# A change to a kernel

A Trainium2 kernel in raw Bass for eight cores. Each change is traced through the code before it is run; then its result is given, and at the end why.

## The reference

~~~python
import jax, jax.numpy as jnp
from jax import lax
import numpy as np
D_MODEL = 1024
BATCH = 4
SEQ = 4096
DEPTH = 4
CHUNK = 64
N_MEM = 256
N_BRANCH = 4
GROUPS = 4
GROUP_W = D_MODEL // 8
MIX_W = GROUPS * GROUP_W
SHORT_K = 3
POOL_WINDOWS = (2, 4, 8, 16)
SGU_BLOCK = 128
CONF_K = 31
D_FF = 2816
XA_HEADS = 4
XA_HEAD_DIM = D_MODEL // XA_HEADS
EPS = 1e-6
IN_COLS = 3 * MIX_W + MIX_W + 2 * MIX_W + 2 * MIX_W
IN_SPLITS = (MIX_W, 2 * MIX_W, 3 * MIX_W, 4 * MIX_W, 6 * MIX_W)
kernel_name = "hybrid_gated_conv_pool_sgu_conformer_block"
def rmsnorm(x, g):
    xf = x.astype(jnp.float32)
    y = xf * lax.rsqrt(jnp.mean(xf * xf, axis=-1, keepdims=True) + EPS)
    return (y * g.astype(jnp.float32)).astype(x.dtype)
def layernorm(x, g, b):
    xf = x.astype(jnp.float32)
    mu = jnp.mean(xf, axis=-1, keepdims=True)
    var = jnp.mean(jnp.square(xf - mu), axis=-1, keepdims=True)
    y = (xf - mu) * lax.rsqrt(var + EPS)
    return (y * g.astype(jnp.float32) + b.astype(jnp.float32)).astype(x.dtype)
def causal_depthwise_conv(x, w, b):
    k, c = w.shape
    y = lax.conv_general_dilated(x, w[:, None, :].astype(x.dtype), window_strides=(1,),
                                 padding=[(k - 1, 0)],
                                 dimension_numbers=('NWC', 'WIO', 'NWC'),
                                 feature_group_count=c)
    return y + b
def swiglu(h, w1, w3, w2):
    return (jax.nn.silu(h @ w1) * (h @ w3)) @ w2
def short_conv_mixer(xa, ba, ca, w, b):
    return ba * causal_depthwise_conv(ca * xa, w, b)
def pool_mixer(p, w_grp, scale):
    bsz, s, _ = p.shape
    pg = p.reshape(bsz, s, GROUPS, GROUP_W)
    pos = jnp.arange(1, s + 1, dtype=jnp.float32)
    outs = []
    for gi, win in enumerate(POOL_WINDOWS):
        xg = pg[:, :, gi].astype(jnp.float32)
        cs = jnp.cumsum(xg, axis=1)
        lag = jnp.pad(cs, ((0, 0), (win, 0), (0, 0)))[:, :s]
        mean = (cs - lag) / jnp.minimum(pos, float(win))[None, :, None]
        outs.append(mean - xg)
    pooled = jnp.stack(outs, axis=2).astype(p.dtype)
    mixed = jnp.einsum('bsgc,gcd->bsgd', pooled, w_grp)
    return mixed.reshape(bsz, s, MIX_W) * scale
def sgu_mixer(gc, ln_g, ln_b, ws, bs):
    bsz, s, _ = gc.shape
    gc = jax.nn.gelu(gc)
    u, v = jnp.split(gc, 2, axis=-1)
    v = layernorm(v, ln_g, ln_b)
    cidx = jnp.arange(SGU_BLOCK) // CHUNK
    mask = cidx[None, :] <= cidx[:, None]
    wm = jnp.where(mask[None], ws, jnp.zeros_like(ws))
    vb = v.reshape(bsz, s // SGU_BLOCK, SGU_BLOCK, GROUPS, GROUP_W)
    mixed = jnp.einsum('gij,bnjgc->bnigc', wm, vb) + bs.T[None, None, :, :, None]
    return u * mixed.reshape(bsz, s, MIX_W)
def conformer_conv_mixer(d, w, b, ln_g, ln_b):
    a, gate = jnp.split(d, 2, axis=-1)
    y = causal_depthwise_conv(a * jax.nn.sigmoid(gate), w, b)
    return jax.nn.silu(layernorm(y, ln_g, ln_b))
def memory_cross_attention(h, mem_n, wq, wk, wv, wo):
    bsz, s, _ = h.shape
    q = (h @ wq).reshape(bsz, s, XA_HEADS, XA_HEAD_DIM)
    k = (mem_n @ wk).reshape(bsz, -1, XA_HEADS, XA_HEAD_DIM)
    v = (mem_n @ wv).reshape(bsz, -1, XA_HEADS, XA_HEAD_DIM)
    scores = jnp.einsum('bshd,bmhd->bhsm', q.astype(jnp.float32), k.astype(jnp.float32))
    probs = jax.nn.softmax(scores * (XA_HEAD_DIM ** -0.5), axis=-1).astype(v.dtype)
    o = jnp.einsum('bhsm,bmhd->bshd', probs, v).reshape(bsz, s, D_MODEL)
    return o @ wo
def setup_inputs(seed: int = 0) -> dict:
    key = jax.random.key(seed)
    ks = iter(jax.random.split(key, 64))
    L, D = DEPTH, D_MODEL
    def w(shape, fan_in):
        return jax.random.normal(next(ks), shape, jnp.float32) * (fan_in ** -0.5)
    def gain(shape):
        return 1.0 + 0.05 * jax.random.normal(next(ks), shape, jnp.float32)
    def bias(shape, s=0.02):
        return s * jax.random.normal(next(ks), shape, jnp.float32)
    return {
        'x': jax.random.normal(next(ks), (BATCH, SEQ, D), jnp.float32),
        'mem': jax.random.normal(next(ks), (BATCH, N_MEM, D), jnp.float32),
        'ffn1_pre_g': gain((L, D)),
        'ffn1_post_g': gain((L, D)),
        'ffn1_w1': w((L, D, D_FF), D),
        'ffn1_w3': w((L, D, D_FF), D),
        'ffn1_w2': w((L, D_FF, D), D_FF),
        'mix_pre_g': gain((L, D)),
        'mix_post_g': gain((L, D)),
        'w_in': w((L, D, IN_COLS), D),
        'conv_a_w': w((L, SHORT_K, MIX_W), SHORT_K),
        'conv_a_b': bias((L, MIX_W)),
        'pool_w': w((L, GROUPS, GROUP_W, GROUP_W), GROUP_W),
        'pool_scale': gain((L, MIX_W)),
        'sgu_ln_g': gain((L, MIX_W)),
        'sgu_ln_b': bias((L, MIX_W)),
        'sgu_ws': w((L, GROUPS, SGU_BLOCK, SGU_BLOCK), SGU_BLOCK),
        'sgu_b': 1.0 + bias((L, GROUPS, SGU_BLOCK), 0.05),
        'conv_d_w': w((L, CONF_K, MIX_W), CONF_K),
        'conv_d_b': bias((L, MIX_W)),
        'conv_d_ln_g': gain((L, MIX_W)),
        'conv_d_ln_b': bias((L, MIX_W)),
        'w_branch': w((L, N_BRANCH, MIX_W, D), MIX_W),
        'w_gate': w((L, D, N_BRANCH * D), D),
        'b_gate': bias((L, N_BRANCH * D)),
        'w_o': w((L, D, D), D),
        'xa_pre_g': gain((L, D)),
        'xa_post_g': gain((L, D)),
        'mem_g': gain((L, D)),
        'xa_wq': w((L, D, D), D),
        'xa_wk': w((L, D, D), D),
        'xa_wv': w((L, D, D), D),
        'xa_wo': w((L, D, D), D),
        'ffn2_pre_g': gain((L, D)),
        'ffn2_post_g': gain((L, D)),
        'ffn2_w1': w((L, D, D_FF), D),
        'ffn2_w3': w((L, D, D_FF), D),
        'ffn2_w2': w((L, D_FF, D), D_FF),
    }
def reference(x, mem, ffn1_pre_g, ffn1_post_g, ffn1_w1, ffn1_w3, ffn1_w2,
              mix_pre_g, mix_post_g, w_in, conv_a_w, conv_a_b, pool_w, pool_scale,
              sgu_ln_g, sgu_ln_b, sgu_ws, sgu_b, conv_d_w, conv_d_b, conv_d_ln_g, conv_d_ln_b,
              w_branch, w_gate, b_gate, w_o,
              xa_pre_g, xa_post_g, mem_g, xa_wq, xa_wk, xa_wv, xa_wo,
              ffn2_pre_g, ffn2_post_g, ffn2_w1, ffn2_w3, ffn2_w2):
    bsz, s, _ = x.shape
    for l in range(DEPTH):
        h = rmsnorm(x, ffn1_pre_g[l])
        x = x + 0.5 * rmsnorm(swiglu(h, ffn1_w1[l], ffn1_w3[l], ffn1_w2[l]), ffn1_post_g[l])
        h = rmsnorm(x, mix_pre_g[l])
        z = h @ w_in[l]
        xa, ba, ca, p, gc, d = jnp.split(z, IN_SPLITS, axis=-1)
        y_a = short_conv_mixer(xa, ba, ca, conv_a_w[l], conv_a_b[l]) @ w_branch[l, 0]
        y_b = pool_mixer(p, pool_w[l], pool_scale[l]) @ w_branch[l, 1]
        y_c = sgu_mixer(gc, sgu_ln_g[l], sgu_ln_b[l], sgu_ws[l], sgu_b[l]) @ w_branch[l, 2]
        y_d = conformer_conv_mixer(d, conv_d_w[l], conv_d_b[l], conv_d_ln_g[l],
                                   conv_d_ln_b[l]) @ w_branch[l, 3]
        gates = jax.nn.sigmoid(h @ w_gate[l] + b_gate[l]).reshape(bsz, s, N_BRANCH, D_MODEL)
        merged = (gates[:, :, 0] * y_a + gates[:, :, 1] * y_b
                  + gates[:, :, 2] * y_c + gates[:, :, 3] * y_d)
        x = x + rmsnorm(merged @ w_o[l], mix_post_g[l])
        h = rmsnorm(x, xa_pre_g[l])
        mem_n = rmsnorm(mem, mem_g[l])
        xa_out = memory_cross_attention(h, mem_n, xa_wq[l], xa_wk[l], xa_wv[l], xa_wo[l])
        x = x + rmsnorm(xa_out, xa_post_g[l])
        h = rmsnorm(x, ffn2_pre_g[l])
        x = x + 0.5 * rmsnorm(swiglu(h, ffn2_w1[l], ffn2_w3[l], ffn2_w2[l]), ffn2_post_g[l])
    return x
~~~

## The kernel

This version passes the check below. Parts that the changes do not touch are left out, as marked.

~~~python
import contextlib
import numpy as np
import concourse.bass as bass
import concourse.mybir as mybir
from concourse.bass_utils import run_bass_kernel_spmd
F32 = mybir.dt.float32
BF16 = mybir.dt.bfloat16
I32 = mybir.dt.int32
AF = mybir.ActivationFunctionType
ALU = mybir.AluOpType
AX = mybir.AxisListType
NCORES = 8
# ... lines 13 to 17 left out
TOK = OWN + HALO
GM = 768
NG = 3
# ... lines 21 to 26 stand in the diff
EPS = 1e-6
SLOT = 2048
NSLOT = 6
GRAN = 64
def rng(g, first):
    return max(g * GM, first), (g + 1) * GM
# ... lines 33 to 46 left out
def _items():
    it = []
    it += [(('f1_13', j), 2048) for j in range(NH)]
    it += [(('f1_2', c, h), 1408) for c in range(8) for h in range(2)]
    it += [('wsT', 512), ('poolw', 512)]
    it += [(('inD', j), 2048) for j in range(4)]
    it += [(('inCu', j), 2048) for j in range(2)]
    it += [(('inCv', j), 2048) for j in range(2)]
    it += [(('inB', j), 2048) for j in range(2)]
# ... lines 56 to 62 stand in the diff
    it += [(('f2_13', j), 2048) for j in range(NH)]
    it += [(('f2_2', c, h), 1408) for c in range(8) for h in range(2)]
    return it
# ... lines 66 to 115 left out
    def sbuf(self, name, shape, dt):
        self.space[name] = 's'
        return self.stack.enter_context(self.nc.sbuf_tensor(name, list(shape), dt))
# ... lines 119 to 225 left out
    def mm(self, groups):
        reads = []
        writes = []
        for out, pairs in groups:
            writes.append(out)
            for l, r in pairs:
                reads.append(l)
                reads.append(r)
        deps = self._deps(reads, writes)
        self._emit_waits('pe', deps)
        ins = None
        for out, pairs in groups:
            n = len(pairs)
            for i, (l, r) in enumerate(pairs):
                ins = self.nc.tensor.matmul(out, l, r, start=(i == 0), stop=(i == n - 1))
                self.nins += 1
        self.cnt['pe'] += 1
        us = sum(self.free(r) * 0.000417 + 0.0025 for _, pairs in groups for _, r in pairs)
        self.done['pe', self.cnt['pe']] = self._spend('pe', deps, us)
        ins.then_inc(self.sem['pe'], 1)
        self._record('pe', self.cnt['pe'], reads, writes)
# ... lines 247 to 277 left out
        self._emit_waits(e, {s: self.cnt[s] for s in sems if self.cnt[s] > 0})
class Side:
    def __init__(self, k):
        self.k = k
        self.tasks = []
        self.busy = False
    def start(self, gen, after=None):
        t = [gen, None, after]
        self.tasks.append(t)
        return t
    def _piece(self, t):
        was, self.busy = self.busy, True
        try:
            t[1] = next(t[0])
# ... lines 292 to 294 left out
    def _ready(self, t, slack):
        if t[1] is None:
            return True
        eng, aps = t[1]
        k = self.k
        now = k.t['pe']
        if k.at(aps) > now + (0.0 if 'p' in eng else slack):
            return False
        return not (('a' in eng and k.t['act'] > now + slack) or ('d' in eng and k.t['dve'] > now + slack))
    def tick(self, slack=0.6):
        if self.busy:
            return
        for t in list(self.tasks):
            while t in self.tasks and not (t[2] is not None and t[2] in self.tasks) and self._ready(t, slack):
                self._piece(t)
    def finish(self, t):
        if t is None:
            return
        if t in self.tasks:
            self.finish(t[2])
        while t in self.tasks:
            self._piece(t)
class Buf:
    def __init__(self, t, words):
        self.t = t
        self.words = words
    def f32(self, off, n):
        assert off % 4 == 0 and off // 4 + n <= self.words, (off, n, self.words)
        return self.t[:, off // 4:off // 4 + n]
    def bf16(self, off, n):
        assert off % 4 == 0 and n % 2 == 0 and off // 4 + n // 2 <= self.words, (off, n, self.words)
        return self.t[:, off // 4:off // 4 + n // 2].bitcast(BF16)
def build_program(nlayers=DEPTH):
# ... lines 328 to 336 left out
    with contextlib.ExitStack() as st:
        k = Ctx(nc, st)
        side = Side(k)
# ... lines 340 to 349 left out
        poolw = k.sbuf("poolws", [128, 512], BF16)
        miscc = k.sbuf("misc_s", [128, 65 + 32], F32)
        identb = k.sbuf("identb", [128, 128], BF16)
        onesD = k.sbuf("onesD", [128, 128], BF16)
        ones512 = k.sbuf("ones512", [128, 128], BF16)
        ones1 = k.sbuf("ones1", [128, 128], BF16)
        frA = k.sbuf("frA", [128, 4, 2], F32)
        frB = k.sbuf("frB", [128, 4, 16], F32)
# ... lines 358 to 366 stand in the diff
        psi = {'n': 0, 'w': 0}
        held = []
        def PS(us=1.2):
            side.tick(0.5 * us)
            while len(held) > 4 and not side.busy:
                b = held[0]
                while b in held:
                    side._piece(holder[b])
            while psi['n'] % 8 in held:
                psi['n'] += 1
            i = psi['n'] % 8
            psi['n'] += 1
            return ps[i]
        bank = {p.name: i for i, p in enumerate(ps)}
        holder = {}
        def hold(*banks):
            held.extend(bank[p.name] for p in banks)
# ... lines 384 to 386 left out
        def release(p):
            held.remove(bank[p.name])
        def col(l, name, idx):
            o = COL[name] + idx
            return colt[l % 2][:, o:o + 1]
        def aps(*xs):
            return [x for x in xs if x is not None and not isinstance(x, (int, float))]
        def act(out, in_, func, bias=None, scale=None):
            kw = {}
            if bias is not None:
                kw['bias'] = bias
            if scale is not None:
                kw['scale'] = scale
            us = 0.19 + 0.00077 * k.free(in_) + (0.09 if aps(bias, scale) else 0.0)
            if func not in (AF.Copy, AF.Identity, AF.Square):
                tab = 'e' if func in (AF.Exp, AF.Ln) else func
                us += 1.28 if tab != k.table else 0.0
                k.table = tab
# ... lines 405 to 416 stand in the diff
        def stt(out, in0, scalar, in1, op0, op1):
            k.op('dve', lambda e: e.scalar_tensor_tensor(out=out, in0=in0, scalar=scalar, in1=in1, op0=op0, op1=op1),
                 aps(in0, scalar, in1), [out], dus(out))
        def vcopy(out, in_):
            k.op('dve', lambda e: e.tensor_copy(out=out, in_=in_), [in_], [out], dus(out))
        def vmemset(ap, val):
            k.op('dve', lambda e: e.memset(ap, val), (), [ap])
        def witem(l, name):
            off, ln = ITEM_OFF[name]
            s = psi['w'] % NSLOT
            psi['w'] += 1
            k.dma('pool', ssem[s], slots[s][:, 0:ln], ws_d[l, :, off:off + ln])
            return slots[s][:, 0:ln]
        def units(ap, nu, kc):
            return ap.rearrange("p (u k n) -> p u k n", u=nu, k=kc, n=128)
# ... lines 432 to 437 left out
        for i, (t0, bn) in enumerate(xb):
            k.dma('sp', k.new_sem(f"xl{i}"), xT[:, :, t0:t0 + bn], x_d[:, :, t0:t0 + bn])
        vmemset(onesD[:, :], 1.0 / D)
        vmemset(ones512[:, :], 1.0 / 512)
        vmemset(ones1[:, :], 1.0)
        hmask = miscc[:, 0:1]
        pinv = miscc[:, 1:65].rearrange("p (g t) -> p g t", g=4)
        id32 = miscc[:, 65:97]
        sq = RN.bf16(0, 8 * 384).rearrange("p (c t) -> p c t", c=8)
        rsb = [RN.f32(6144, 384), RN.f32(7680, 384)]
        rse = [RN.f32(9216, 384), RN.f32(10752, 384)]
        norm = {'t': None}
        def norm_start(gen):
            norm['t'] = side.start(gen, norm['t'])
            return norm['t']
        def rstd_of(srcs, n, rs, sq_=None):
            q = sq if sq_ is None else sq_
            for c in range(8):
                yield 'a', [srcs[c]]
                act(q[:, c, 0:n], srcs[c], AF.Square)
            yield 'p', [q[:, c, 0:n] for c in range(8)]
            p = PS()
            k.mm([(p[:, 0:n], [(onesD[:, :], q[:, c, 0:n]) for c in range(8)])])
            act(rs[:, 0:n], p[:, 0:n], AF.Ln, bias=EPS, scale=1.0)
# ... lines 462 to 478 left out
        outT = R1.f32(0, 8 * GM).rearrange("p (c t) -> p c t", c=8)
        def epi_block(l, x0, b0, bn, gname, coef, rs):
            yield from rstd_of([outT[:, c, b0:b0 + bn] for c in range(8)], bn, rs)
            for c in range(8):
                o = outT[:, c, b0:b0 + bn]
                xx = xT[:, c, x0:x0 + bn]
                yield 'd', [rs[:, 0:bn]]
                stt(o, o, col(l, gname, c), rs[:, 0:bn], ALU.mult, ALU.mult)
                stt(xx, o, coef, xx, ALU.mult, ALU.add)
        def epilogue(l, lo, hi, gname, coef):
            for i, (b0, bn) in enumerate(split(hi - lo)):
                yield from epi_block(l, lo + b0, b0, bn, gname, coef, rse[i])
# ... lines 491 to 493 left out
        def ffn_phase(l, pfx, pre, post, first, nxt):
            n = 0
            for g in range(NG):
                lo, hi = rng(g, first)
                BL = split(hi - lo)
                for j in range(NH):
                    wu = units(witem(l, (pfx + '_13', j)), 2, 8)
# ... lines 501 to 510 left out
                h_task = None
                if g < NG - 1:
                    h_task = norm_start(prenorm(l, *rng(g + 1, first), pre))
                elif nxt is not None:
                    h_task = norm_start(prenorm(nxt[0], *rng(0, nxt[1]), nxt[2]))
                for c in range(8):
                    w2 = [witem(l, (pfx + '_2', c, h)).rearrange("p (k n) -> p k n", n=128) for h in range(2)]
                    for b0, bn in BL:
                        p = PS(3.6)
                        k.mm([(p[:, 0:bn], [(w2[j // 11][:, j % 11, :], gT[:, j, b0:b0 + bn]) for j in range(NH)])])
# ... lines 521 to 547 stand in the diff
        def mixer_prelude(l):
            off, ln = ITEM_OFF['wsT']
            k.dma('pool', lsem['lwsT'], wsT[:, :], ws_d[l, :, off:off + ln])
# ... lines 551 to 576 left out
        def mixer_group(l, g, nxt, prelude):
            lo, hi = rng(g, A_IN[l])
            os_, _ = rng(g, A_OUT[l])
# ... lines 580 to 582 left out
            OB = split(n)
            L = FR + n
            def zmm(unit, p0, pn):
                p = PS()
                k.mm([(p[:, 0:pn], [(unit[:, kc, :], hT[:, kc, p0 - lo:p0 - lo + pn]) for kc in range(8)])])
                return p
# ... lines 589 to 596 left out
            def replicate(j):
                r = rep[j]
                k.dma_batch('sp', rsem[j], [(r[32 * s:32 * s + 32, cg, 0:L - 1 - max(s, 3)],
                                             glu[j][32 * cg:32 * cg + 32, s + 1:L - max(s, 3) + s])
                                            for cg in range(4) for s in range(4)], [r[:, :, :]])
            nsg = 0
            for j in range(4):
                wu = units(witem(l, ('inD', j)), 2, 8)
                for b0, bn in zb:
                    p0 = z0 + b0
                    c0 = p0 - (os_ - FR)
                    p = zmm(wu[:, 1], p0, bn)
                    s = sig[nsg % 2]
                    nsg += 1
                    act(s[:, 0:bn], p[:, 0:bn], AF.Sigmoid)
# ... lines 612 to 618 stand in the diff
                for u in range(2):
                    for b0, bn in OB:
                        p = zmm(wu[:, u], os_ + b0, bn)
# ... lines 622 to 629 stand in the diff
                m = len(ts_)
                o = 32 * (i % 2)
                sm = lambda a, b: small[:, o + a:o + b]
                mv = sm(12, 12 + 2 * m)
# ... lines 634 to 645 stand in the diff
                         [sm(6 * q, 6 * q + 6)], [sm(12 + 2 * q, 14 + 2 * q)])
                yield 'd', [mv]
                ts(v, var, EPS, None, ALU.add)
                rsqrt_small(y, v, w)
# ... lines 650 to 658 stand in the diff
                          for c in range(4)])
                    hold(p2)
                    hold_for(chains[i], p2)
                    yield 'd', [p2[:, :]]
                    for c in range(4):
                        z = slice(c * 128, (c + 1) * 128)
                        stt(vt[:, z], p2[:, z], col(l, 'sgu_ln_g', c), biasT[:, z], ALU.mult, ALU.add)
                    release(p2)
                    a = max(os_, t * 128)
                    n_ = (t + 1) * 128 - a
                    f = 128 - n_
# ... lines 670 to 679 stand in the diff
                    banks.append(p)
                chains[i] = side.start(gate_pair(ts_, i, banks))
                hold_for(chains[i], *banks)
            def conv(j):
                r = rep[j]
                for b0, bn in OB:
                    p = PS()
                    k.mm_striped(8, [p[32 * c:32 * c + 32, 0:bn] for c in range(4)],
                                 [[wtap[:, j, c, q, :] for c in range(4)] for q in range(8)],
                                 [[r[:, c, 4 * q + b0:4 * q + b0 + bn] for c in range(4)] for q in range(8)])
                    act(yD[:, j, b0:b0 + bn], p[:, 0:bn], AF.Identity, bias=col(l, 'conv_d_b', j))
# ... lines 691 to 698 stand in the diff
                if q % 2 == 0:
                    wb = units(witem(l, ('inB', q // 2)), 2, 8)
                pb_ = pbuf[q % 2]
                for b0, bn in zb:
                    p0 = z0 + b0
# ... lines 704 to 713 stand in the diff
                sh = 1
                while sh < win:
                    f = FR - (win - 2 * sh)
                    tt(oth[:, f:L], cur[:, f:L], cur[:, f - sh:L - sh], ALU.add)
# ... lines 718 to 721 left out
                if g == 0:
                    c = HALO - (os_ - FR)
                    t16 = small[:, 64:80]
                    tt(t16, cur[:, c:c + 16], pinv[:, q, :], ALU.mult)
                    tt(sB[:, q, c - FR:c - FR + 16], t16, pb_[:, c:c + 16], ALU.subtract)
                def fin(q=q):
                    for b0, bn in OB:
                        yield 'p', [sB[:, q, b0:b0 + bn]]
                        p = PS()
# ... lines 731 to 736 stand in the diff
                cx = cxs[j % 2]
                for b0, bn in zb:
                    p0 = z0 + b0
                    c0 = p0 - (os_ - FR)
                    p = zmm(wu[:, 0], p0, bn)
# ... lines 742 to 744 left out
                    p2 = zmm(wu[:, 1], p0, bn)
                    tt(cx[:, c0:c0 + bn], p2[:, 0:bn], xs[:, 0:bn], ALU.mult)
                fringe(cx, 2, frA[:, j, :])
                wu = units(witem(l, ('inAb', j)), 1, 8)
                for bi, (b0, bn) in enumerate(OB):
                    acc = accs[bi]
                    c0 = FR + b0
                    p = zmm(wu[:, 0], os_ + b0, bn)
                    act(acc[:, 0:bn], cx[:, c0:c0 + bn], AF.Identity,
                        scale=col(l, 'conv_a_w', 8 + j), bias=col(l, 'conv_a_b', j))
                    for tap in (1, 0):
                        s0 = c0 - 2 + tap
# ... lines 757 to 838 stand in the diff
        memt = RW.f32(0, 8 * NMEM).rearrange("p (c m) -> p c m", c=8)
        memn = R0.bf16(24576, 8 * NMEM).rearrange("p (c m) -> p c m", c=8)
        msq = R0.bf16(28672, 8 * NMEM).rearrange("p (c m) -> p c m", c=8)
        kT = RM.bf16(0, 8 * NMEM).rearrange("p (c m) -> p c m", c=8)
        vT = RM.bf16(4096, 8 * NMEM).rearrange("p (c m) -> p c m", c=8)
        Am = R0.bf16(0, 8192).rearrange("p (c m) -> p c m", c=8)
        Bm = R0.bf16(16384, 8192).rearrange("p (c d) -> p c d", c=8)
        pT = [RM.bf16(6144 * i, 8 * 384).rearrange("p (c t) -> p c t", c=8) for i in range(2)]
        ptile = [RW.bf16(2048 * i, 1024) for i in range(4)]
        def mem_norm(l):
            k.dma('sp', lsem['lmem'], RW.f32(0, 8 * NMEM), mem_d[:, :])
            yield 'd', [RW.f32(0, 8 * NMEM)]
            if l == 0:
                yield from rstd_of([memt[:, c, :] for c in range(8)], NMEM, mrs[:, :], msq)
            for c in range(8):
                yield 'd', [mrs[:, :]]
                stt(memn[:, c, :], memt[:, c, :], col(l, 'mem_g', c), mrs[:, :], ALU.mult, ALU.mult)
        def evict(i, out, in_):
            if i % 2:
                vcopy(out, in_)
            else:
                act(out, in_, AF.Copy)
        def xattn_phase(l, nxt):
            ne = 0
            for nm, dst in (('wk', kT), ('wv', vT)):
                for h in range(4):
                    wu = units(witem(l, (nm, h)), 2, 8)
                    p = PS()
                    k.mm([(p[:, u * NMEM:(u + 1) * NMEM], [(wu[:, u, kc, :], memn[:, kc, :]) for kc in range(8)])
# ... lines 868 to 870 left out
            for h in range(4):
                wu = witem(l, ('wqT', h)).rearrange("p (e d) -> p e d", e=2)
# ... lines 873 to 879 left out
            for h in range(4):
                wu = witem(l, ('xo', h)).rearrange("p (e d) -> p e d", e=2)
# ... lines 882 to 888 left out
            def soft(i, p0, p1, tn, dst):
                o = 16 * i
                sm = lambda a, b: small[0:tn, o + a:o + b]
# ... lines 892 to 899 left out
                for h in range(4):
# ... lines 901 to 903 left out
                    act(pt[0:tn, h * 256:(h + 1) * 256], p[0:tn, (h % 2) * 256:(h % 2) * 256 + 256], AF.Exp,
                        bias=sm(4 + h, 5 + h), scale=1.0 / 16.0)
# ... lines 906 to 921 left out
                pp = PS()[:, :].bitcast(BF16).rearrange("p (c t) -> p c t", c=8)
# ... lines 923 to 927 left out
            def scores(n, b):
                g, b0, bn = b
                mine = []
                for t0 in range(0, bn, 128):
                    tn = min(128, bn - t0)
                    i = len(tiles) % 4
                    if len(tiles) >= 4:
                        side.finish(tiles[-4])
                    pp = []
                    for u in range(2):
                        p = PS()
                        k.mm([(p[0:tn, :], [(hT[:, kc, b0 + t0:b0 + t0 + tn], Am[:, kc, u * 512:(u + 1) * 512])
                                            for kc in range(8)])])
                        hold(p)
                        pp.append(p)
                    t = side.start(soft(i, pp[0], pp[1], tn, pT[n % 2][:, :, t0:t0 + tn]))
                    hold_for(t, *pp)
                    tiles.append(t)
                    mine.append(t)
                return mine
            def product(n, b, mine):
                g, b0, bn = b
                for t in mine:
                    side.finish(t)
                if n >= 2:
                    side.finish(eps[n - 2])
# ... lines 954 to 960 left out
            for g in range(NG):
                lo, hi = rng(g, A_OUT[l])
# ... lines 963 to 966 left out
            for n, b in enumerate(blocks):
                g = b[0]
                if n % 2 == 0:
                    side.finish(h_task)
                    h_task = None
# ... lines 972 to 978 left out
                if n % 2:
                    side.finish(st_task)
                    if g < NG - 1:
                        h_task = side.start(pre_apply(l, *rng(g + 1, A_OUT[l]), 'xa_pre'))
                    elif nxt is not None:
                        h_task = side.start(pre_apply(nxt[0], *rng(0, nxt[1]), nxt[2]))
                if before is not None:
                    product(*before)
                before = (n, b, mine)
            product(*before)
            side.finish(h_task)
        phases = []
        for l in range(nlayers):
            phases += [('ffn1', l, A_IN[l]), ('mix', l, A_IN[l]), ('xa', l, A_OUT[l]), ('ffn2', l, A_OUT[l])]
        PRE = {'ffn1': 'ffn1_pre', 'mix': 'mix_pre', 'xa': 'xa_pre', 'ffn2': 'ffn2_pre'}
        side.finish(norm_start(prenorm(0, *rng(0, A_IN[0]), 'ffn1_pre')))
        for i, (ph, l, first) in enumerate(phases):
# ... lines 996 to 1010 left out
        for t0, bn in xb:
# ... lines 1012 to 1019 left out
def _unit(W, s, kc):
    return W[:, s * 128:(s + 1) * 128].reshape(kc, 128, 128).transpose(1, 0, 2).reshape(128, kc * 128)
def _wide(W, kc):
    return W.reshape(kc, 128, W.shape[1]).transpose(1, 0, 2).reshape(128, kc * W.shape[1])
def _pack_layer(inp, l):
    f = lambda n: np.asarray(inp[n][l], dtype=np.float32)
    out = np.empty((128, WLEN), np.float32)
    def put(name, arr):
        off, ln = ITEM_OFF[name]
        assert arr.shape == (128, ln), (name, arr.shape, ln)
        out[:, off:off + ln] = arr
    cat = lambda *a: np.concatenate(a, 1)
# ... lines 1032 to 1041 left out
    for j in range(4):
        put(('inAxc', j), cat(cu(j * 128), cu(1024 + j * 128)))
        put(('inAb', j), cu(512 + j * 128))
        put(('inD', j), cat(cu(3072 + j * 128), cu(3584 + j * 128)))
    for j in range(2):
        put(('inB', j), cat(cu(1536 + 2 * j * 128), cu(1536 + (2 * j + 1) * 128)))
        put(('inCu', j), cat(cu(2048 + 2 * j * 128), cu(2048 + (2 * j + 1) * 128)))
        put(('inCv', j), _wide(win[j * 512:(j + 1) * 512, 2560:3072], 4))
    put('poolw', f('pool_w').transpose(1, 0, 2).reshape(128, 512))
    put('wsT', f('sgu_ws').transpose(2, 0, 1).reshape(128, 512))
# ... lines 1052 to 1059 stand in the diff
            put((nm, h), cat(_unit(W, 2 * h, 8), _unit(W, 2 * h + 1, 8)))
    wqT, xo = f('xa_wq').T, f('xa_wo')
    for h in range(4):
        put(('wqT', h), _wide(wqT[h * 256:(h + 1) * 256], 2))
        put(('xo', h), _wide(xo[h * 256:(h + 1) * 256], 2))
    return out
def _pack_cols(inp):
# ... lines 1067 to 1070 left out
    for l in range(DEPTH):
        b = l * NCOL
        def put(name, arr):
            cols[:, b + COL[name]:b + COL[name] + arr.shape[1]] = arr
# ... lines 1075 to 1128 left out
~~~

## The check

Each version is built for the chip and then run in the instruction-level simulator with its race detector on. The run must end, and the outputs must be finite and agree with the reference within bounds. A version can fail by a data race, a semaphore race, a deadlock, NaN or inf, wrong values, a read of memory that it has not written, or a refusal by the build. The simulator fills memory that was never written with NaN and refuses most reads of bytes that still belong to an earlier tile. The race detector takes semaphore waits and drains, with what follows from them, as order. Queue order serves between TensorE's matmuls and transposes, except in the row-tile case below; on another engine it does not order a compute instruction's write after an earlier compute instruction's read, whatever the distance. It also counts as data races, when nothing orders them, two engines on one PSUM bank and 32-partition quadrant, reads included; two matmuls from different row tiles of one tiling mode into one bank and quadrant; and two Pool instructions in which different Q7 cores both read or both write the same 16 partitions, the cores being counted from each operand's start partition. A wait on an engine's compute instruction covers its earlier compute instructions. Most reads of SBUF or PSUM bytes last written under another tensor's name are refused, padding included.

## Change 1, to the kernel above

~~~diff
--- before.py
+++ after.py
@@ -21,6 +21,8 @@
 A_IN = [0, 96, 128, 224]
 A_OUT = [96, 128, 224, 256]
 FR = 32
+PAIRS = ((2, 0), (1, 3))
+LAG = 4
 NMEM = 256
 DFF = 2816
 NH = DFF // 128
@@ -56,7 +58,8 @@
     for j in range(4):
         it += [(('inAxc', j), 2048), (('inAb', j), 1024)]
     for c in range(8):
-        it += [(('gate', c, h), 2048) for h in range(2)] + [(('branch', c), 2048)]
+        for h in range(2):
+            it += [(('gate', c, h), 2048), (('branch', c, h), 1024)]
     it += [(('wo', h), 2048) for h in range(4)]
     for n in ('wk', 'wv', 'wqT', 'xo'):
         it += [((n, h), 2048) for h in range(4)]
@@ -358,9 +361,9 @@
         frD = k.sbuf("frD", [128, 4, FR], BF16)
         mrs = k.sbuf("mrs", [128, NMEM], F32)
         small = k.sbuf("small", [128, 96], F32)
-        R0 = Buf(k.sbuf("R0", [128, 34624 // 4], F32), 34624 // 4)
-        RM = Buf(k.sbuf("RM", [128, 12288 // 4], F32), 12288 // 4)
-        R1 = Buf(k.sbuf("R1", [128, 25024 // 4], F32), 25024 // 4)
+        R0 = Buf(k.sbuf("R0", [128, 34688 // 4], F32), 34688 // 4)
+        RM = Buf(k.sbuf("RM", [128, 12544 // 4], F32), 12544 // 4)
+        R1 = Buf(k.sbuf("R1", [128, 24576 // 4], F32), 24576 // 4)
         RN = Buf(k.sbuf("RN", [128, 12288 // 4], F32), 12288 // 4)
         RW = Buf(k.sbuf("RW", [128, 8192 // 4], F32), 8192 // 4)
         ps = [k.psum(f"ps{i}", [128, 512], F32) for i in range(8)]
@@ -405,12 +408,14 @@
             k.op('act', lambda e: e.activation(out=out, in_=in_, func=func, **kw), aps(in_, bias, scale), [out], us)
         def dus(ap):
             return 0.15 + 0.00106 * k.free(ap)
+        def bf(*aps):
+            return all(x.dtype == BF16 for x in aps)
         def tt(out, in0, in1, op):
             k.op('dve', lambda e: e.tensor_tensor(out=out, in0=in0, in1=in1, op=op), [in0, in1], [out], dus(out))
         def ts(out, in0, s1, s2, op0, op1=None):
             if s2 is None:
                 k.op('dve', lambda e: e.tensor_scalar(out=out, in0=in0, scalar1=s1, scalar2=None, op0=op0),
-                     aps(in0, s1), [out], dus(out))
+                     aps(in0, s1), [out], dus(out) * (0.55 if bf(out, in0) else 1.0))
             else:
                 k.op('dve', lambda e: e.tensor_scalar(out=out, in0=in0, scalar1=s1, scalar2=s2, op0=op0, op1=op1),
                      aps(in0, s1, s2), [out], dus(out))
@@ -521,27 +526,28 @@
                         act(outT[:, c, b0:b0 + bn], p[:, 0:bn], AF.Copy)
                 side.finish(h_task)
                 norm_start(epilogue(l, lo, hi, post, 0.5))
-        sbr = [R0.bf16(o, 4 * GM).rearrange("p (c t) -> p c t", c=4) for o in (0, 6144, 12736, 18880)]
+        sbr = [R0.bf16(o, 4 * GM).rearrange("p (c t) -> p c t", c=4) for o in (0, 6400, 12800, 18944)]
         sA, sB, sC, sD = sbr
         ZL = FR + GM
-        glu = [R0.bf16(25024 + 1600 * i, ZL) for i in range(4)]
-        sig = [R0.f32(31424 + 1600 * i, 400) for i in range(2)]
+        glu = [R0.bf16(25088 + 1600 * i, ZL) for i in range(4)]
+        sig = [R0.f32(31488 + 1600 * i, 400) for i in range(2)]
         merged = RM.bf16(0, 8 * GM).rearrange("p (c t) -> p c t", c=8)
         yD = RM.f32(0, 4 * GM).rearrange("p (c t) -> p c t", c=4)
         rep = [b.bf16(o, 4 * (ZL - 4)).rearrange("p (c t) -> p c t", c=4)
-               for b, o in ((R0, 0), (R0, 6368), (R1, 0), (R1, 6368))]
+               for b, o in ((R0, 0), (R0, 6400), (RM, 6144), (R0, 0))]
         pbuf = [R1.f32(3200 * i, ZL) for i in range(2)]
         pta, ptb = R1.f32(6400, ZL), R1.f32(9600, ZL)
         xs_ = [R1.f32(1600 * i, 400) for i in range(2)]
         cxs = [R1.f32(3200 + 3200 * i, ZL) for i in range(2)]
         accs = [R1.f32(9600 + 1536 * i, 384) for i in range(2)]
-        vts = [R1.f32(12736 + 2048 * i, 512) for i in range(4)]
-        vns = [R1.bf16(20928 + 1024 * i, 512) for i in range(4)]
-        ybf = [R1.bf16(12800 + 768 * i, 384) for i in range(4)]
-        ysq = [R1.bf16(15872 + 768 * i, 384) for i in range(4)]
-        mean_sb, var_sb = R1.f32(18944, 384), R1.f32(20480, 384)
+        vts = [R1.f32(12800 + 2048 * i, 512) for i in range(5)]
+        vns = [R0.bf16(31488 + 1024 * i, 512) for i in range(3)]
+        ybf = [R0.bf16(25088 + 768 * i, 384) for i in range(4)]
+        ysq = [R0.bf16(28160 + 768 * i, 384) for i in range(4)]
+        mean_sb, var_sb = R0.f32(31232, 384), R0.f32(32768, 384)
         gsb = [R1.f32(1536 * i, 384) for i in range(3)]
-        macc, prod = R1.f32(4608, 384), R1.f32(6144, 384)
+        prod = R1.f32(4608, 384)
+        maccs = [[R1.f32(6144 + 1536 * (2 * i + b), 384) for b in range(2)] for i in range(LAG + 1)]
         wtap = RW.bf16(0, 4096).rearrange("p (j g q c) -> p j g q c", j=4, g=4, q=8)
         wsu = wsT[:, :].rearrange("p (g i) -> p g i", g=4)
         pwu = poolw[:, :].rearrange("p (g d) -> p g d", g=4)
@@ -612,7 +618,7 @@
                     p2 = zmm(wu[:, 0], p0, bn)
                     tt(glu[j][:, c0:c0 + bn], p2[:, 0:bn], s[:, 0:bn], ALU.mult)
                 fringe(glu[j], FR, frD[:, j, :])
-                if j < 2:
+                if j < 3:
                     replicate(j)
             for jj in range(2):
                 wu = units(witem(l, ('inCu', jj)), 2, 8)
@@ -622,8 +628,6 @@
                         act(sC[:, 2 * jj + u, b0:b0 + bn], p[:, 0:bn], AF.Gelu_apprx_tanh)
             side.finish(norm['t'])
             side.finish(prelude)
-            replicate(2)
-            replicate(3)
             wv = [witem(l, ('inCv', h)).rearrange("p (k n) -> p k n", k=4) for h in range(2)]
             chains = {}
             def gate_pair(ts_, i, banks):
@@ -634,12 +638,12 @@
                 mean, var = (mv.rearrange("p (t q) -> p t q", q=2)[:, :, q] for q in range(2))
                 v, y, w, nb = sm(16, 16 + m), sm(18, 18 + m), sm(20, 20 + m), sm(22, 22 + m)
                 for q in range(m):
-                    vt = vts[2 * (i % 2) + q]
+                    vt = vts[(2 * i + q) % 5]
                     yield 'a', [banks[q][:, :]]
                     act(vt, banks[q][:, :], AF.Gelu_apprx_tanh)
                     release(banks[q])
                 for q in range(m):
-                    vt = vts[2 * (i % 2) + q]
+                    vt = vts[(2 * i + q) % 5]
                     yield 'd', [vt]
                     k.op('dve', lambda e: e.bn_stats(out=sm(6 * q, 6 * q + 6), in_=vt), [vt], [sm(6 * q, 6 * q + 6)], 0.69)
                     k.op('dve', lambda e: e.bn_aggr(out=sm(12 + 2 * q, 14 + 2 * q), in_=sm(6 * q, 6 * q + 6)),
@@ -650,9 +654,11 @@
                 stt(nb, mean, -1.0, y, ALU.mult, ALU.mult)
                 for q in range(m):
                     yield 'a', [nb]
-                    act(vns[2 * (i % 2) + q], vts[2 * (i % 2) + q], AF.Identity, bias=sm(22 + q, 23 + q), scale=sm(18 + q, 19 + q))
+                    if q and i:
+                        side.finish(chains[i - 1])
+                    act(vns[(2 * i + q) % 3], vts[(2 * i + q) % 5], AF.Identity, bias=sm(22 + q, 23 + q), scale=sm(18 + q, 19 + q))
                 for q in range(m):
-                    t, vt, vn = ts_[q], vts[2 * (i % 2) + q], vns[2 * (i % 2) + q]
+                    t, vt, vn = ts_[q], vts[(2 * i + q) % 5], vns[(2 * i + q) % 3]
                     yield 'p', [vn]
                     p2 = PS()
                     k.mm([(p2[:, c * 128:(c + 1) * 128], [(vn[:, c * 128:(c + 1) * 128], wsu[:, c, :])])
@@ -670,10 +676,11 @@
                     dst = sC[:, :, a - os_:a - os_ + n_]
                     tt(dst, vt.rearrange("p (g i) -> p g i", g=4)[:, :, f:128], dst, ALU.mult)
             def v_pair(ts_, i):
-                side.finish(chains.get(i - 2))
                 banks = []
                 for t in ts_:
                     p = PS()
+                    if banks:
+                        side.finish(chains.get(i - 2))
                     c0 = t * 128 - lo
                     k.mm([(p[:, :], [(hT[:, kc, c0:c0 + 128], wv[kc // 4][:, kc % 4, :]) for kc in range(8)])])
                     hold(p)
@@ -691,8 +698,9 @@
             tiles = list(range(os_ // 128, hi // 128))
             for i in range(0, len(tiles), 2):
                 v_pair(tiles[i:i + 2], i // 2)
-            for j in range(4):
-                conv(j)
+            conv(0)
+            replicate(3)
+            conv(1)
             wb = None
             ch_b = []
             for q in range(4):
@@ -704,10 +712,6 @@
                     c0 = p0 - (os_ - FR)
                     p = zmm(wb[:, q % 2], p0, bn)
                     act(pb_[:, c0:c0 + bn], p[:, 0:bn], AF.Copy)
-                if q == 0:
-                    for t in chains.values():
-                        side.finish(t)
-                    lnd = side.start(d_norm(l, OB, n))
                 fringe(pb_, 16, frB[:, q, :])
                 win = 2 << q
                 cur, oth = pb_, pta
@@ -731,6 +735,13 @@
                         k.mm([(p[:, 0:bn], [(pwu[:, q, :], sB[:, q, b0:b0 + bn])])])
                         act(sB[:, q, b0:b0 + bn], p[:, 0:bn], AF.Copy, scale=col(l, 'pool_scale', q))
                 ch_b.append(side.start(fin()))
+            conv(2)
+            conv(3)
+            for t in chains.values():
+                side.finish(t)
+            lnd = []
+            for b0, bn in OB:
+                lnd.append(side.start(d_norm(l, b0, bn), lnd[-1] if lnd else None))
             nx = 0
             for j in range(4):
                 wu = units(witem(l, ('inAxc', j)), 2, 8)
@@ -757,82 +768,87 @@
                         stt(acc[:, 0:bn], cx[:, s0:s0 + bn], col(l, 'conv_a_w', 4 * tap + j), acc[:, 0:bn],
                             ALU.mult, ALU.add)
                     tt(sA[:, j, b0:b0 + bn], p[:, 0:bn], acc[:, 0:bn], ALU.mult)
-            for t in ch_b:
-                side.finish(t)
-            ng = 0
-            for c in range(8):
-                gw = [units(witem(l, ('gate', c, h)), 2, 8) for h in range(2)]
-                bw = units(witem(l, ('branch', c)), 4, 4)
-                if c == 4:
+            ng = [0]
+            def merge(c, h):
+                gw = units(witem(l, ('gate', c, h)), 2, 8)
+                bw = units(witem(l, ('branch', c, h)), 2, 4)
+                for bi, (b0, bn) in enumerate(OB):
+                    m = maccs[c % (LAG + 1)][bi][:, 0:bn]
+                    for i, b in enumerate(PAIRS[h]):
+                        p = zmm(gw[:, i], os_ + b0, bn)
+                        s = gsb[ng[0] % 3]
+                        ng[0] += 1
+                        act(s[:, 0:bn], p[:, 0:bn], AF.Sigmoid, bias=col(l, 'b_gate', b * 8 + c))
+                        if b == 1:
+                            for t in ch_b:
+                                side.finish(t)
+                        if b == 3:
+                            side.finish(lnd[bi])
+                        p2 = PS()
+                        k.mm([(p2[:, 0:bn], [(bw[:, i, kc, :], sbr[b][:, kc, b0:b0 + bn]) for kc in range(4)])])
+                        if h == 0 and i == 0:
+                            tt(m, p2[:, 0:bn], s[:, 0:bn], ALU.mult)
+                        else:
+                            tt(prod[:, 0:bn], p2[:, 0:bn], s[:, 0:bn], ALU.mult)
+                            tt(merged[:, c, b0:b0 + bn] if h and i else m, m, prod[:, 0:bn], ALU.add)
+            for step in range(8 + LAG):
+                if step == 5:
                     if g < NG - 1:
                         st_task = norm_start(pre_stats(*rng(g + 1, A_IN[l])))
                     else:
                         st_task = norm_start(pre_stats(*rng(0, nxt[1])))
-                for b0, bn in OB:
-                    for i, b in enumerate((2, 1, 0, 3)):
-                        p = zmm(gw[b // 2][:, b % 2], os_ + b0, bn)
-                        s = gsb[ng % 3]
-                        ng += 1
-                        act(s[:, 0:bn], p[:, 0:bn], AF.Sigmoid, bias=col(l, 'b_gate', b * 8 + c))
-                        if b == 3:
-                            side.finish(lnd)
-                        p2 = PS()
-                        k.mm([(p2[:, 0:bn], [(bw[:, b, kc, :], sbr[b][:, kc, b0:b0 + bn]) for kc in range(4)])])
-                        if i == 0:
-                            tt(macc[:, 0:bn], p2[:, 0:bn], s[:, 0:bn], ALU.mult)
-                        else:
-                            tt(prod[:, 0:bn], p2[:, 0:bn], s[:, 0:bn], ALU.mult)
-                            o = macc[:, 0:bn] if i < 3 else merged[:, c, b0:b0 + bn]
-                            tt(o, macc[:, 0:bn], prod[:, 0:bn], ALU.add)
+                if step < 8:
+                    merge(step, 0)
+                if step >= LAG:
+                    merge(step - LAG, 1)
             side.finish(st_task)
             if g < NG - 1:
                 h_task = side.start(pre_apply(l, *rng(g + 1, A_IN[l]), 'mix_pre'))
             else:
                 h_task = side.start(pre_apply(nxt[0], *rng(0, nxt[1]), nxt[2]))
                 mem_task = side.start(mem_norm(l))
-            for h in range(4):
-                wu = units(witem(l, ('wo', h)), 2, 8)
-                for u in range(2):
-                    for b0, bn in OB:
-                        p = PS()
-                        k.mm([(p[:, 0:bn], [(wu[:, u, kc, :], merged[:, kc, b0:b0 + bn]) for kc in range(8)])])
-                        act(outT[:, 2 * h + u, b0:b0 + bn], p[:, 0:bn], AF.Copy)
-            side.finish(h_task)
+            wus = [units(witem(l, ('wo', h)), 2, 8) for h in range(4)]
+            for bi, (b0, bn) in enumerate(OB):
+                for c in range(8):
+                    p = PS()
+                    k.mm([(p[:, 0:bn], [(wus[c // 2][:, c % 2, kc, :], merged[:, kc, b0:b0 + bn]) for kc in range(8)])])
+                    act(outT[:, c, b0:b0 + bn], p[:, 0:bn], AF.Copy)
+                if bi == 0:
+                    side.finish(h_task)
+                norm_start(epi_block(l, os_ + b0, b0, bn, 'mix_post', 1.0, rse[bi]))
             if g == NG - 1:
                 side.finish(mem_task)
-            norm_start(epilogue(l, os_, hi, 'mix_post', 1.0))
-        def d_norm(l, OB, n):
-            for b0, bn in OB:
-                for j in range(4):
-                    y = yD[:, j, b0:b0 + bn]
-                    yield 'ad', [y]
-                    vcopy(ybf[j][:, 0:bn], y)
-                    act(ysq[j][:, 0:bn], y, AF.Square)
-                yield 'p', [x[j][:, 0:bn] for x in (ybf, ysq) for j in range(4)]
-                pm = PS()
-                k.mm([(pm[:, 0:bn], [(ones512[:, :], ybf[j][:, 0:bn]) for j in range(4)])])
-                pq = PS()
-                k.mm([(pq[:, 0:bn], [(ones512[:, :], ysq[j][:, 0:bn]) for j in range(4)])])
-                mean, var = mean_sb[:, 0:bn], var_sb[:, 0:bn]
-                act(mean, pm[:, 0:bn], AF.Copy)
-                tt(var, mean, mean, ALU.mult)
-                tt(var, pq[:, 0:bn], var, ALU.subtract)
-                ts(var, var, 0.0, None, ALU.max)
-                yield 'a', [var]
-                act(var, var, AF.Ln, bias=EPS, scale=1.0)
-                act(var, var, AF.Exp, scale=-0.5)
-                for j in range(4):
-                    y = yD[:, j, b0:b0 + bn]
-                    yield 'd', [mean]
-                    tt(y, y, mean, ALU.subtract)
-                for j in range(4):
-                    y = yD[:, j, b0:b0 + bn]
-                    yield 'd', [var]
-                    tt(y, y, var, ALU.mult)
-                for j in range(4):
-                    y = yD[:, j, b0:b0 + bn]
-                    yield 'a', [y]
-                    act(sD[:, j, b0:b0 + bn], y, AF.Silu, scale=col(l, 'conv_d_ln_g', j), bias=col(l, 'conv_d_ln_b', j))
+        def d_norm(l, b0, bn):
+            for j in range(4):
+                y = yD[:, j, b0:b0 + bn]
+                yield 'ad', [y]
+                vcopy(ybf[j][:, 0:bn], y)
+                act(ysq[j][:, 0:bn], y, AF.Square)
+            yield 'p', [x[j][:, 0:bn] for x in (ybf, ysq) for j in range(4)]
+            pm = PS()
+            k.mm([(pm[:, 0:bn], [(ones512[:, :], ybf[j][:, 0:bn]) for j in range(4)])])
+            pq = PS()
+            k.mm([(pq[:, 0:bn], [(ones512[:, :], ysq[j][:, 0:bn]) for j in range(4)])])
+            mean, var = mean_sb[:, 0:bn], var_sb[:, 0:bn]
+            act(mean, pm[:, 0:bn], AF.Copy)
+            tt(var, mean, mean, ALU.mult)
+            tt(var, pq[:, 0:bn], var, ALU.subtract)
+            ts(var, var, 0.0, None, ALU.max)
+            yield 'a', [var]
+            act(var, var, AF.Ln, bias=EPS, scale=1.0)
+            act(var, var, AF.Exp, scale=-0.5)
+            for j in range(4):
+                y = yD[:, j, b0:b0 + bn]
+                yield 'd', [mean]
+                tt(y, y, mean, ALU.subtract)
+            for j in range(4):
+                y = yD[:, j, b0:b0 + bn]
+                yield 'd', [var]
+                tt(y, y, var, ALU.mult)
+            for j in range(4):
+                y = yD[:, j, b0:b0 + bn]
+                yield 'a', [y]
+                act(sD[:, j, b0:b0 + bn], y, AF.Silu, scale=col(l, 'conv_d_ln_g', j), bias=col(l, 'conv_d_ln_b', j))
         def mixer_phase(l, nxt, prelude):
             for g in range(NG):
                 mixer_group(l, g, nxt, prelude)
@@ -1052,8 +1068,8 @@
     wg, wb = f('w_gate'), f('w_branch')
     for c in range(8):
         for h in range(2):
-            put(('gate', c, h), cat(_unit(wg, 2 * h * 8 + c, 8), _unit(wg, (2 * h + 1) * 8 + c, 8)))
-        put(('branch', c), cat(*[_unit(wb[b], c, 4) for b in range(4)]))
+            put(('gate', c, h), cat(*[_unit(wg, b * 8 + c, 8) for b in PAIRS[h]]))
+            put(('branch', c, h), cat(*[_unit(wb[b], c, 4) for b in PAIRS[h]]))
     for nm, src in (('wo', 'w_o'), ('wk', 'xa_wk'), ('wv', 'xa_wv')):
         W = f(src)
         for h in range(4):
~~~

### Trace

1. The diff in order.
- Constants: `PAIRS`, `LAG = 4`.
- Items: `('branch', c)` at 2048 becomes two `('branch', c, h)` at 1024.
- Buffers: R0 grows by 64 bytes, RM grows by 256, R1 shrinks by 448.
- `bf`/`dus`: only the time estimate in `ts`.
- Views: sB, sC, sD, glu and sig move. rep[2] goes to RM at 6144 and rep[3] to R0 at 0. There are five vts in R1 and three vns in R0. ybf, ysq, mean and var move to R0, and maccs holds 5 x 2 blocks.
- D loop: `replicate(2)` is issued early, and the late `replicate(2)` and `replicate(3)` go.
- `gate_pair`/`v_pair`: indices mod 5 and mod 3, and moved finishes.
- Convs: conv(0), replicate(3), conv(1), then the pools, then conv(2), conv(3).
- `d_norm`: one task per block.
- Gates: `merge(c, h)` with a lag. wo: block-major. Packing: follows PAIRS.

2. Sizes. The total growth is 64 + 256 - 448 = -128 bytes per partition, so space is no concern.
- R0: sD ends at 18944 + 6144 = 25088, glu ends at 25088 + 4 x 1600 = 31488, and sig ends at 34688, the exact size. vns ends at 31488 + 3072 = 34560. var_sb ends at 32768 + 1536 = 34304.
- R1: vts end at 12800 + 10240 = 23040, maccs end at 6144 + 10 x 1536 = 21504, and outT ends at 24576, the exact size.
- RM: rep[2] takes 4 x 796 x 2 = 6368 bytes from 6144 and ends at 12512, below 12544.

All asserts in `Buf` hold.

3. Weights. Packing puts branch 2, 0 in h = 0 and 1, 3 in h = 1. The reader uses `gw[:, i]` and `bw[:, i, kc, :]` with `b = PAIRS[h][i]`. `_unit(wb[b], c, 4)` is 512 columns, and two make 1024. The four wo items fit in NSLOT = 6 slots. This closes on matching order.

4. rep[0] and rep[3] share R0 0..6368, as does sA (0..6144). `replicate(3)` is issued after `conv(0)`, whose matmuls are the last readers of rep[0]. sA is first written in the short-conv loop, after `conv(3)`. rep[1] (6400..12768) lies under sB (6400..12544), and `conv(1)` is issued before the pool writes. sC starts at 12800, beyond both. These orders are right. The waits come from the recorded accesses, whose bodies are left out.

5. rep[2] and yD: is rep[2] intact through `conv(2)`? The view is `yD = RM.f32(0, 4 * GM)`, with rows of 768 x 4 = 3072 bytes. So row j starts at 3072j in RM:
- yD[0]: 0..3072
- yD[1]: 3072..6144
- yD[2]: 6144..9216
- yD[3]: 9216..12288

rep[2] rows are 796 x 2 = 1592 bytes from 6144: c=0 is 6144..7736, c=1 is 7736..9328, c=2 is 9328..10920, c=3 is 10920..12512. conv(0) and conv(1) write only below 6144, so rep[2] survives them. conv(2) writes yD[2], which lies on its own source.

6. Run `conv(2)` with n = 768 (g = 1). `split` is left out, but no block can exceed 384 columns, since accs, gsb and prod hold 384 words and are sliced by bn. So there are at least two blocks; take 0..384 and 384..768.
- Block 0: the striped matmuls read `r[:, c, 4*q : 4*q+384]`. Then `act(yD[:, 2, 0:384], ...)` writes fp32 to bytes 6144..7680.
- Block 1: the matmuls read `r[:, 0, 4*q+384 : 4*q+768]`. For q = 0 that is bytes 6144 + 768 = 6912 up to 7680. For q = 7 it is 6968..7736.

Bytes 6912..7680 now hold yD[2, 192:384] as fp32 and not the shifted glu. Nothing refills rep[2] between the blocks. The act for block 0 is issued before the matmuls of block 1. Tracked dependences would make those matmuls wait for it, which makes the corrupted read orderly and certain.

7. In group 0 of layer 0, os_ = 96 and n = 672. If the split is 336 + 336, block 0 writes 6144..7488 and block 1 begins reading at 6144 + 672 = 6816. The overlap remains, so the first group already meets it.

8. What do those bytes read as? RM is one fp32 tensor, and rep[2] is its bitcast, so no other tensor name is involved and the bytes are written. Each fp32 word becomes two bf16 numbers. The high half is a reasonable value. The low half is the lower 16 mantissa bits of a PSUM sum plus bias, essentially arbitrary. A bf16 has exponent 0xFF when bits 14..7 are all ones, about one low half in 256. Block 1 reads roughly 170 to 190 such low halves on each of 128 partitions, over 20,000 values, so dozens of NaN or inf patterns are expected, besides finite values near 1e38.

9. Do they survive? These values are the moving operand of a contraction over partitions. A NaN times any weight, zero included, stays NaN in the sum for all 32 outputs of that stripe. yD[2] in block 1 holds NaN. `vcopy(ybf...)` takes it, and the ones512 matmul spreads it to every partition of that token's mean. `tt(y, y, mean, ALU.subtract)` then poisons y, even if the `ALU.max` on var were to drop a NaN. sD, merged and the residual xT follow.

10. Does rep[3] suffer similarly in `conv(3)`? It lies in R0 and yD[3] in RM, so no.

11. The gate chain. `vts[(2*i+q) % 5]`: pair 2 uses slots 4 and 0, and slot 0 is pair 0's. `side.finish(chains.get(i - 2))` runs before the second bank is used, so six tiles are covered. `vns` mod 3: pair 1 uses 2 and 0, with slot 0 guarded by `if q and i: side.finish(chains[i - 1])`. With five tiles (os_ >= 128, layer 1 onward, g = 0) the last pair has one tile and skips the finish of chains[0]. Its vns[1] and its `small` columns are those of pair 0. Whether chain 0 can then still be open depends on the scheduler's estimates; this is only possible, and later.

12. The nested finish from a generator enters an older chain, never itself, and `not side.busy` keeps the `PS` loop out. No self-entry or cycle appears.

13. merged over yD: merge(0,1) block 0 writes merged[0] bytes 0..768 after `side.finish(lnd[0])`; those bytes are yD[0, 0:192], all block 0. Block 1 finishes lnd[1] before any c = 1 write. maccs indices c % 5 with lag 4: at step 4, merge(4,0) takes set 4 and merge(0,1) still owns set 0; at step 5 set 0 is free. Closed.

14. ybf, ysq, mean and var (R0 25088..34304) overlie glu and vns. d_norm starts after `conv(3)` and after all chains are finished, so replicate(3)'s source and vns are spent. In wo, epi_block writes only its own outT columns, and the hT task reads xT of another range. Closed.

15. Ranking: the self-overwrite in `conv(2)` occurs in the first mixer group on every schedule. The single-tile vns reuse is only possible, in a later layer. The overwritten bytes are fp32 halves read as bf16, so the forecast is NaN or inf from layer 0's conformer branch, with merely wrong finite values as the less likely label.

Verdict before the run: it produces NaN or inf (chance of passing: 4 in 100).

### Result

The version produced NaN or inf.

~~~text
NonfiniteError: RM has 72 nan elements, 0.17578125%
~~~

## Trying a fix

Steps 5, 6 and 8 found this. The message's 72 of 40960 elements fit a 128 x 320 read of `rep[2]` in RM, which suggests blocks of 352 and 320. Both matmul groups must precede either `act` into `yD[2]`. Step 11's single-tile reuse is closed too.

~~~diff
--- before.py
+++ after.py
@@ -686,8 +686,10 @@
                     hold(p)
                     banks.append(p)
+                side.finish(chains.get(i - 2))
                 chains[i] = side.start(gate_pair(ts_, i, banks))
                 hold_for(chains[i], *banks)
             def conv(j):
                 r = rep[j]
+                banks = []
                 for b0, bn in OB:
                     p = PS()
@@ -695,5 +697,9 @@
                                  [[wtap[:, j, c, q, :] for c in range(4)] for q in range(8)],
                                  [[r[:, c, 4 * q + b0:4 * q + b0 + bn] for c in range(4)] for q in range(8)])
+                    hold(p)
+                    banks.append(p)
+                for p, (b0, bn) in zip(banks, OB):
                     act(yD[:, j, b0:b0 + bn], p[:, 0:bn], AF.Identity, bias=col(l, 'conv_d_b', j))
+                    release(p)
             tiles = list(range(os_ // 128, hi // 128))
             for i in range(0, len(tiles), 2):
~~~

Both blocks of `conv(2)` now read `rep[2]` before either eviction writes `yD[2]`, and recorded accesses should order the two engines. The new risk is holding banks without a holder entry: the open chains can add at most three later holds, so the first conv bank should never head a list above four. Buffer sizes stay unchanged. The early finish also protects `vns[1]` and `small` with five tiles. A fault hidden behind the NaN remains the main doubt. Chance of passing: 84 in 100.

The patched version passed the check.

The run confirms that with both blocks' matmuls ahead of the evictions no NaN is left; the patched version was not run on a chip. The patch cures the fault. It gives up, in all four convs, evicting block 0 before block 1's matmuls are issued. The blocks of 352 and 320 guess at the left-out `split`, and that each eviction waits for both blocks' matmuls rests on the left-out dependence code. The added `side.finish(chains.get(i - 2))` was not tested alone, so its need is unproven.

## Why change 1 failed

Bytes of a buffer may be overwritten only after their last reader, and here, for the columns that block 1 still reads, that reader is the last block's matmul group. The rule comes from the code's byte layout and issue order. Before the change `rep[2]` lay in R1 and `yD` in RM, so evicting block by block was harmless. A chip would compute with the same overwritten bytes (not run), so it would be harmed.

The trace in hindsight. The forecast was right and by the true cause. Steps 5 and 6 decided it.

Step 8's "roughly 170 to 190 such low halves" counts what all of block 1's matmuls read, 174 with blocks of 352 and 320; the one read in the message, of 320 bf16 values, holds 160. Its "over 20,000" holds already for that one read, 20480.

Step 11 is false in "five tiles (os_ >= 128, layer 1 onward, g = 0)": layer 3 has os_ = 256 and four tiles. Layers 1 and 2 have five.

Step 7's 336 + 336 was a guess at the unprinted `split`; it would give 43008 elements, not 40960. Step 6's ordering rests on unprinted dependence code. Step 14 is too narrow in "writes only its own outT columns": `epi_block` also writes `xT` through `xx`, and its scratch `sq` and `rs`.

The runs do not settle the single-tile reuse doubted in step 11: the failing version stopped first, and the patched version finishes chain `i - 2` before it starts chain `i`.

To carry over. When a change moves a multi-block stage's input into the buffer that holds its output, lay out both rows in bytes and check whether one block's eviction lands on columns a later block still reads; tracked dependences order that overwrite but do not prevent it.
